# A change to a kernel

A Trainium2 kernel in Tile. Each change is traced through the code before it is run; then its result is given, and at the end why.

## The inputs

From the reference program:

~~~python
D_MODEL = 2048
BATCH = 1
SEQ = 128
DEPTH = 2
DEC_BATCH = 1
DEC_SEQ = 512
PAST_LEN = 128
GRID_W = 64
D_MIX = D_MODEL
ATT_HEADS = 8
ATT_KV_HEADS = 2
GQA_GROUP = ATT_HEADS // ATT_KV_HEADS
HEAD_DIM = 128
ATT_WIDTH = ATT_HEADS * HEAD_DIM
KV_WIDTH = ATT_KV_HEADS * HEAD_DIM
WINDOW = 128
ATT_BLOCK = 128
ROPE_BASE = 10000.0
HG_HEADS = 4
HG_DK = 128
HG_DV = 128
HG_KW = HG_HEADS * HG_DK
HG_WIDTH = HG_HEADS * HG_DV
HG_CHUNK = 32
GATE_EPS = 1e-6
CV_WIDTH = D_MIX - ATT_WIDTH - HG_WIDTH
CONV_TAPS = 31
SPLITS = (ATT_WIDTH, KV_WIDTH, KV_WIDTH, ATT_WIDTH,
          HG_KW, HG_WIDTH, HG_KW, HG_KW, HG_WIDTH,
          CV_WIDTH, CV_WIDTH, CV_WIDTH)
SPLIT_POINTS = tuple(int(s) for s in np.cumsum(SPLITS)[:-1])
D_IN = int(sum(SPLITS))
ALPHA = float((2 * DEPTH) ** 0.25)
BETA = float((8 * DEPTH) ** -0.25)
NEG = -1e30
kernel_name = "hymba_hgrn2_swa_conformer_dit_step"
F32 = jnp.float32
_drawn_inputs = setup_inputs
def setup_inputs(seed: int = 0) -> dict:
    key = jax.random.key(seed)
    ks = jax.random.split(key, 20)
    def nrm(k, shape, s):
        return s * jax.random.normal(k, shape, F32)
    col_scales = (1.0, 1.0, BETA, 1.0, 1.0, BETA, 1.0, 1.0, 1.0, BETA, 1.0, 1.0)
    col_scale = jnp.concatenate([jnp.full((n,), s, F32) for n, s in zip(SPLITS, col_scales)])
    return {
        "x_prompt": nrm(ks[0], (BATCH, SEQ, D_MODEL), 1.0),
        "x_sample": nrm(ks[1], (DEC_BATCH, DEC_SEQ, D_MODEL), 1.0),
        "cache_k": nrm(ks[2], (DEC_BATCH, DEPTH, PAST_LEN, ATT_KV_HEADS, HEAD_DIM), 1.0),
        "cache_v": nrm(ks[3], (DEC_BATCH, DEPTH, PAST_LEN, ATT_KV_HEADS, HEAD_DIM), 1.0),
        "state_hgrn": nrm(ks[4], (DEC_BATCH, DEPTH, 2, HG_HEADS, HG_DK, HG_DV), 0.5),
        "c": nrm(ks[5], (DEC_BATCH, D_MODEL), 1.0),
        "c_ctx": nrm(ks[6], (D_MODEL,), 1.0),
        "ada_w": nrm(ks[7], (DEPTH, D_MODEL, 3 * D_MODEL), 0.5 * D_MODEL ** -0.5),
        "ada_b": nrm(ks[8], (DEPTH, 3 * D_MODEL), 0.02),
        "w_in": nrm(ks[9], (DEPTH, D_MODEL, D_IN), D_MODEL ** -0.5) * col_scale,
        "w_out": nrm(ks[10], (DEPTH, D_MIX, D_MODEL), BETA * D_MIX ** -0.5),
        "attn_sink": nrm(ks[11], (DEPTH, ATT_HEADS), 0.5),
        "hg_lower_bounds": nrm(ks[12], (2, DEPTH, HG_KW), 0.5),
        "hg_norm_w": 1.0 + nrm(ks[13], (DEPTH, HG_WIDTH), 0.02),
        "conv_w": nrm(ks[14], (DEPTH, CONV_TAPS, CV_WIDTH), CONV_TAPS ** -0.5),
        "conv_b": nrm(ks[15], (DEPTH, CV_WIDTH), 0.02),
        "conv_ln_w": 1.0 + nrm(ks[16], (DEPTH, CV_WIDTH), 0.02),
        "conv_ln_b": nrm(ks[17], (DEPTH, CV_WIDTH), 0.02),
        "ln_w": 1.0 + nrm(ks[18], (DEPTH, D_MODEL), 0.02),
        "ln_b": nrm(ks[19], (DEPTH, D_MODEL), 0.02),
    }
def setup_inputs(seed=0):
    import zlib
    import numpy as np
    out = dict(_drawn_inputs(seed))
    spreads = {}
    factors = {'cache_k': 8.0,
     'cache_v': 8.0,
     'state_hgrn': 8.0,
     'attn_sink': 64.0,
     'hg_norm_w': 53.177,
     'conv_b': 8.0,
     'conv_ln_w': 188.657,
     'conv_ln_b': 186.12}
    for name, (base, spread) in spreads.items():
        noise = np.random.default_rng([zlib.crc32(name.encode()), seed]).standard_normal(out[name].shape)
        drawn = base * np.exp(spread * noise) if base else spread * noise
        out[name] = __import__('jax').numpy.asarray(drawn.astype(out[name].dtype))
    for name, factor in factors.items():
        out[name] = (out[name] * factor).astype(out[name].dtype)
    return out
~~~

## The kernel

This version passes the check below. Parts that the changes do not touch are left out, as marked.

~~~python
import numpy as np
from collections import deque
from contextlib import ExitStack
import concourse.bass as bass
import concourse.tile as tile
from concourse import mybir
from concourse._compat import with_exitstack
F32 = mybir.dt.float32
F32R = mybir.dt.float32r
BF16 = mybir.dt.bfloat16
U8 = mybir.dt.uint8
AF = mybir.ActivationFunctionType
ALU = mybir.AluOpType
AX = mybir.AxisListType
P = 128
D = 2048
KT = 16
T = 640
TT = 5
DEPTH = 2
ALPHA = float((2 * DEPTH) ** 0.25)
SC = 128.0 ** -0.5
CLAMP = 1.0 - 1e-6
NEG = -1e30
TAPS = 31
UW = 15 + 128 + 15 + 512 + 15
AW = 128 + 15 + 512
SLOT = 688
OFF = {"aq": 0, "ak": 1024, "av": 1280, "ag": 1536, "hq": 2560, "hi": 3072, "hff": 3584,
       "hfb": 4096, "hgate": 4608, "ca": 5120, "cb": 5632, "cgate": 6144}
NTILES = ([(n, j) for j in range(4) for n in ("hff", "hfb", "hi", "hq")]
# ... lines 32 to 36 left out
NN = len(NTILES)
LO0, LO1 = (0, 1, 2, 3), ()
RY = 2
NDV = 1408
W0 = 4
WN = (0, 3, 4)
CY = 5
RWO = 1.0
WKEEP = 3
FL = 3
HF = 3
WLA, WLH = 3, 3
LNA = 4
QY = 3
NPW = 3
# ... lines 52 to 54 left out
AY = 2
LNI = 2
LNP = ((1, 3), (1, 3), (), (), ())
GROUPS = [(0, 512), (512, 512), (1024, 512), (1536, 256), (1792, 256)]
SM = {}
# ... lines 60 to 64 left out
SMW = _o
ADAD = [(0, 2), (1, 1), (1, 0), (1, 2)]
RATE = ((1.0, 0.85, 0.5, 1.2), (0.5, 0.5, 0.0, 0.8))
BLOCK = object()
class Free:
    def __init__(self, items):
        self.f = deque(items)
    def get(self):
        while not self.f:
            yield BLOCK
        return self.f.popleft()
    def put(self, *xs):
        self.f.extend(xs)
class Slots(Free):
    def __init__(self, pool, name, n, w, dt=F32):
        super().__init__(f"{name}{i}" for i in range(n))
        self.pool, self.w, self.dt = pool, w, dt
        self.cur, self.tag = {}, {}
    def take(self, dt=None):
        t, dt = self.f.popleft(), dt or self.dt
        if t not in self.cur or self.cur[t][0] != dt:
            ap = self.pool.tile([P, self.w], dt, name=t)
            self.cur[t] = (dt, ap)
            self.tag[ap.tensor.name] = t
        return self.cur[t][1]
    def get(self, dt=None):
        while not self.f:
            yield BLOCK
        return self.take(dt)
    def getn(self, *dts):
        while len(self.f) < len(dts):
            yield BLOCK
        return [self.take(dt) for dt in dts]
    def put(self, *xs):
        self.f.extend(self.tag[x.tensor.name] for x in xs)
def cap(ap, off, dims):
    return bass.AP(tensor=ap.tensor, offset=ap.offset + off, ap=[ap.ap[0]] + [list(d) for d in dims])
@with_exitstack
def trunk(ctx: ExitStack, tc: tile.TileContext, A: dict):
    nc = tc.nc
    act, dve, pool, pe, sync = nc.scalar, nc.vector, nc.gpsimd, nc.tensor, nc.sync
    sb = ctx.enter_context(tc.tile_pool(name="sb", bufs=1))
    psp = ctx.enter_context(tc.tile_pool(name="psp", bufs=1, space=bass.MemoryType.PSUM))
    drp = ctx.enter_context(tc.tile_pool(name="drp", bufs=1, space=bass.MemoryType.DRAM))
    ctx.enter_context(tc.manual_schedule())
    def new(name, shape, dt=F32):
        return sb.tile(shape, dt, name=name)
    HH = new("HH", [P, TT, KT, P], F32R)
    HL = new("HL", [P, TT, KT, P], F32R)
    RAW = Slots(sb, "raw", 8, 512)
    WH = Slots(sb, "wh", 16, 512, F32R)
    S = Slots(sb, "s", 9, SLOT)
# ... lines 117 to 135 left out
    ATS = [new(f"ats{i}", [P, 4]) for i in range(4)]
    bst = [new(f"bst{i}", [P, 8, 6]) for i in range(5)]
    mv = [new(f"mv{i}", [P, 4]) for i in range(2)]
    zt = [psp.tile([P, 1024], F32, name=f"z{i}") for i in range(2)]
    mb = [psp.tile([P, 512], F32, name=f"m{i}") for i in range(4)]
    ZP = Free(zt)
    M = Free(mb)
    crow = drp.tile([8, 2, 256], F32, name="crow")
    gsc = drp.tile([2, 2, D], F32, name="gsc")
    n0 = drp.tile([T, D], F32, name="n0")
    def region(name, side, tiles):
        p = tc.alloc_tile_pool(name=name, bufs=1, side=side, reuse_waits="tile")
        def make(n, w, dt=F32):
            return p.tile([P, w], dt, name=name + n)
        return p, make, {n: make(n, w) for n, w in tiles}
    SIDE = ("left", "right")
    HGT = (("kt", 2 * T), ("gg", 2 * T), ("q", T), ("v", T))
    outs, hgr, ar = {}, {}, {}
    mix = {}
    def open_layer(l):
        outs[l] = region(f"o{l}", "left", [(f"h{j}", T) for j in range(4)])
        for j in range(4):
            mix[l, 8 + j] = outs[l][2][f"h{j}"]
        for st in range(2):
            hgr[l, st] = region(f"h{l}{st}", SIDE[st], HGT)
    def open_att(l, g):
        st = hgset[l, 2 + g]
        hgr[l, st][0].release()
        p, make, _ = region(f"a{l}{g}", SIDE[st], ())
        ar[l, g] = (p, make, {"k": make("k", T, F32R), "v": make("v", T, F32R), "qa": make("qa", 1024, F32R),
                              "qb": make("qb", 1024, F32R), "op": make("op", 512)})
    def close_layer(l):
        for p in (ar[l, 0], ar[l, 1], outs[l]):
            p[0].release()
    sync.dma_start(out=sm, in_=A["small"])
    sync.dma_start(out=ident, in_=A["ident"])
    pool.memset(scanm, 1.0)
    pool.tensor_copy(ones, scanm[:, 0:P])
    pool.memset(scanm[:, 0:T:128], 0.0)
    zd = {0: Zd.take()}
    pool.memset(zd[0], 0.0)
    pool.memset(eps5, 1e-5)
    pool.memset(eps6, 1e-6)
    scs = S.take()
    scond = scs[:, 0:512].rearrange("p (k c) -> p k c", c=32)
    pool.memset(scs[:, 0:512], 0.0)
    act.activation(scond[:, :, 0:2], sm[:, SM["cond"]:SM["cond"] + 32].rearrange("p (k c) -> p k c", c=2), AF.Silu)
    crs = S.take()
    sync.dma_start(out=crs[0:16, 0:256], in_=A["condr"])
    act.activation(crs[0:16, 0:256], crs[0:16, 0:256], AF.Silu)
    pool.dma_start(out=crow.rearrange("a c k -> (a c) k"), in_=crs[0:16, 0:256])
    S.put(crs)
    def zput(z):
        if isinstance(z, tuple):
            M.put(*z)
        else:
            ZP.put(z)
    def load_consts():
        sync.dma_start(out=cos, in_=A["cos"])
        sync.dma_start(out=sin, in_=A["sin"])
        for t, n, w in ((amask, "amask", 640), (cmask, "cmask", 128)):
            s = S.take()
            sync.dma_start(out=s[:, 0:w], in_=A[n])
            dve.tensor_copy(t, s[:, 0:w])
            S.put(s)
    active = []
    flags = set()
    def wait(*fs):
        while not all(f in flags for f in fs):
            yield BLOCK
    adaq = deque()
    hold = set()
    KEEP = [0]
    credit = [0.0]
    def pump_ada():
        while adaq:
            try:
                return next(adaq[0]) is not BLOCK
            except StopIteration:
                adaq.popleft()
        return False
    def pump(n, rate=0.0):
        credit[0] += rate
        while credit[0] >= 1.0:
            credit[0] -= 1.0
            pump_ada()
        steps = 0
        for g in list(active):
            if steps >= n:
                break
            try:
                if next(g) is not BLOCK:
                    steps += 1
            except StopIteration:
                active.remove(g)
                steps += 1
        return steps
    def pump_until(cond):
        while not cond():
            if pump(1) == 0 and not pump_ada() and not cond():
                raise RuntimeError("blocked")
    def split(hi, lo, src, lo_eng=None, hi_eng=None):
        if hi_eng:
            hi_eng.tensor_copy(hi, src)
        else:
            act.copy(hi, src)
        (lo_eng or dve).tensor_tensor(lo, src, hi.bitcast(F32), op=ALU.subtract)
    def split_add(hi, lo, r):
        act.copy(hi, r)
        act.activation(lo, hi.bitcast(F32), AF.Copy, scale=-1.0)
        pool.dma_start(out=lo.bitcast(F32), in_=r, accum_op=ALU.add)
    def adab(l, part):
        o = SM["adab"] + 48 * l + 16 * part
        return sm[:, o:o + 16]
    def ada_pe(jobs, raws, after):
        tiles = [(jb, kq) for jb in jobs for kq in range(4)]
        fly = deque()
        nxt = 0
        for (part, nch), kq in tiles:
            while nxt < len(tiles) and raws:
                (p2, n2), k2 = tiles[nxt]
                r = raws.popleft()
                sync.dma_start(out=r, in_=A["adaw0"][p2, n2, k2])
                fly.append(r)
                nxt += 1
                if nxt == W0:
# ... lines 262 to 266 left out
            for g in range(4):
                pe.matmul(bank[32 * g:32 * g + 32, 0:256], lhsT=scond[:, 4 * kq + g, :],
                          rhs=r[:, 256 * g:256 * g + 256], start=(kq == 0), stop=(kq == 3))
            raws.append(r)
            if kq < 3:
                continue
            s = S.take()
            dve.tensor_copy(s[:, 0:256], bank[:, 0:256])
            M.put(bank)
# ... lines 276 to 280 left out
            dve.scalar_tensor_tensor(
                (shf, scl)[part][0][:, 2 * nch:2 * nch + 2, :], tmp, float(part),
                adab(0, part)[:, 2 * nch:2 * nch + 2].unsqueeze(2).to_broadcast([P, 2, 2]), op0=ALU.add, op1=ALU.add)
            M.put(b2)
            S.put(s)
            after(part, nch)
    def ada_dve(l, part):
        pi = ADAD.index((l, part))
        rows, fly = deque(), deque()
        tiles = [(kb, q) for kb in range(8) for q in range(8)]
        nrow = nxt = 0
        for kb, q in tiles:
            while nxt < len(tiles) and len(fly) < (HF if hold else FL):
                if fly and len(RAW.f) <= KEEP[0]:
                    break
                r = yield from RAW.get()
                sync.dma_start(out=r, in_=A["adawD"][pi, tiles[nxt][0], tiles[nxt][1]])
                fly.append(r)
                nxt += 1
            if nrow <= kb or (nrow <= min(kb + 1, 7) and q == 4):
                t = yield from S.get()
                sync.dma_start(out=t[:, 0:512], in_=crow[nrow].rearrange("c k -> (c k)").partition_broadcast(P))
                rows.append(t)
                nrow += 1
            yield
            r = fly.popleft()
            for n in range(2):
                if n:
                    yield
                for c in range(2):
                    o = 2 * (2 * q + n) + c
                    dve.scalar_tensor_tensor(junk, r[:, 256 * n:256 * n + 256], 1.0, rows[0][:, 256 * c:256 * c + 256],
                                             op0=ALU.mult, op1=ALU.mult, accum_out=aacc[:, kb, o:o + 1])
            RAW.put(r)
            if q == 7:
                S.put(rows.popleft())
        yield
        b = adab(l, part).unsqueeze(2).to_broadcast([P, KT, 2])
        t = yield from S.get()
        gT = t[:, 32:64].rearrange("p (c k) -> p c k", c=2)
# ... lines 321 to 324 left out
        if part == 2:
# ... lines 326 to 331 left out
            M.put(b2)
            act.dma_start(out=gsc[l].rearrange("c (k p) -> (c k) p", p=P), in_=t[0:32, 128:256])
        S.put(t)
        flags.add(("ada", l, part))
    xq = deque()
    def load_x0(k):
        s = S.take()
        act.dma_start(out=s[:, 0:T], in_=A["xT"][:, k, :])
        xq.append(s)
    def build_h0(k):
        s = xq.popleft()
        for c, (a, b) in enumerate(((0, 128), (128, 640))):
            dve.tensor_scalar(s[:, a:b], s[:, a:b], scl[0][:, k, c:c + 1], shf[0][:, k, c:c + 1],
                              op0=ALU.mult, op1=ALU.add)
        v = s[:, 0:T].rearrange("p (a b) -> p a b", b=P)
        split(HH[:, :, k, :], HL[:, :, k, :], v)
        S.put(s)
        if k + 6 < KT:
            load_x0(k + 6)
# ... lines 351 to 360 left out
    CH = (slice(0, 384), slice(384, T))
    def psum_part(hi, lo):
        out = []
        for c in CH:
            b = yield from M.get()
            n = c.stop - c.start
            pe.matmul(b[:, 0:n], lhsT=ones, rhs=hi[:, c], start=True, stop=False)
            pe.matmul(b[:, 0:n], lhsT=ones, rhs=lo[:, c], start=False, stop=True)
            out.append((c, b[:, 0:n], b))
        return out
    HGS = Free([0, 1])
    hgset = {}
    lock = {"hg": Free([0]), "att": Free([0]), "conv": Free([0])}
    def hv(*st):
        t = hgr[st][2]
        return t["kt"], t["gg"], t["q"], t["v"]
    def zsb(z):
        return z[:, 256:896]
    def e_hf(l, j, d, z):
# ... lines 380 to 393 left out
        if l > 0:
            dve.tensor_scalar(kd, kd, oml[:, d, j:j + 1], None, op0=ALU.mult)
        dve.tensor_scalar(u, kd, CLAMP, None, op0=ALU.min)
        act.activation(u, u, AF.Ln, bias=1.0, scale=-1.0)
        yield
# ... lines 399 to 405 left out
    def to_tokens(vT, v):
        b0 = yield from M.get()
        for c in range(4):
            pe.transpose(b0[:, 128 * c:128 * c + 128], vT[:, 128 * c:128 * c + 128], ident)
        act.copy(v[:, 0:512], b0)
        M.put(b0)
        b1 = yield from M.get()
        pe.transpose(b1[:, 0:128], vT[:, 512:640], ident)
        act.copy(v[:, 512:640], b1[:, 0:128])
        M.put(b1)
# ... lines 416 to 430 left out
    def e_hq(l, j, z):
        yield from wait(("hgset", l, j))
        act.activation(hv(l, hgset[l, j])[2], zsb(z), AF.Silu)
        zput(z)
        flags.add(("hq", l, j))
        yield
    def hg_main(l, j):
# ... lines 438 to 442 left out
        def get(n):
            out = []
            for _ in range(n):
                s = yield from S.get()
                out.append(s)
            return out
        def lev_exp(h, el, er):
            nb = T // (2 * h)
            pool.tensor_tensor(cap(el[:, 0:T], 0, [[h, 2], [2 * h, nb], [1, h]]),
                              cap(GG, h - 1, [[T + 1, 2], [2 * h, nb], [0, h]]),
                              cap(GG, 0, [[T + h, 2], [2 * h, nb], [1, h]]), op=ALU.subtract)
            pool.tensor_tensor(cap(er[:, 0:T], h, [[-h, 2], [2 * h, nb], [1, h]]),
                              cap(GG, h, [[T - h, 2], [2 * h, nb], [1, h]]),
                              cap(GG, h - 1, [[T + 1, 2], [2 * h, nb], [0, h]]), op=ALU.subtract)
            act.activation(el[:, 0:T], el[:, 0:T], AF.Exp)
            act.activation(er[:, 0:T], er[:, 0:T], AF.Exp)
        def lev_mul(h, el, er):
            nb = T // (2 * h)
            o = cap(el[:, 0:T], 0, [[h, 2], [2 * h, nb], [1, h]])
            dve.tensor_tensor(o, o, cap(Kt, 0, [[T + h, 2], [2 * h, nb], [1, h]]), op=ALU.mult)
            dve.scalar_tensor_tensor(er[:, 0:T], er[:, 0:T], SC, q, op0=ALU.mult, op1=ALU.mult)
        def compact(bank, slot, L, R):
            for c in range(TT):
                for b in range(4):
                    o = 128 * c + 32 * b
                    pe.matmul(bank[32 * b:32 * b + 32, 160 * slot + 32 * c:160 * slot + 32 * c + 32],
                              lhsT=L[:, o:o + 32], rhs=R[:, o:o + 32], start=True, stop=True)
        def cpred(half, bank):
            dve.copy_predicated(
                zd[0][:, 320 * half:320 * half + 320].rearrange("p (a c b) -> p a c b", a=2, c=TT),
                cmask[:, 64 * half:64 * half + 64].rearrange("p (a b) -> p a b", a=2).unsqueeze(2)
                .to_broadcast([P, 2, TT, 32]),
                bank[:, 0:320].rearrange("p (a c b) -> p a c b", a=2, c=TT))
        e0, e1 = yield from get(2)
        lev_exp(64, e0, e1)
# ... lines 478 to 488 left out
        def dst(c):
            return bc[:, 0:128] if c == 0 else bl[:, 128 * (c - 1):128 * c]
        for c in range(TT):
            pe.matmul(dst(c), lhsT=e0[:, 128 * c:128 * c + 128], rhs=e1[:, 128 * c:128 * c + 128],
                      start=True, stop=True)
        for c in range(TT):
            for b in range(2):
                o = 128 * c + 64 * b
# ... lines 497 to 520 left out
        def base_exp(d, a, b):
            g = GG[:, T * d:T * d + T]
            dve.tensor_tensor(a[:, 0:T].rearrange("p (n i) -> p n i", i=8), g.rearrange("p (n i) -> p n i", i=8),
                              cap(g, 3, [[8, 80], [0, 8]]), op=ALU.subtract)
            act.activation(b[:, 0:T], a[:, 0:T], AF.Exp, scale=-1.0)
            act.activation(a[:, 0:T], a[:, 0:T], AF.Exp)
        def base_mul(d, a, b):
            dve.tensor_tensor(b[:, 0:T], b[:, 0:T], Kt[:, T * d:T * d + T], op=ALU.mult)
            dve.scalar_tensor_tensor(a[:, 0:T], a[:, 0:T], SC, q, op0=ALU.mult, op1=ALU.mult)
# ... lines 530 to 549 left out
        for b in range(4):
            r = slice(32 * b, 32 * b + 32)
            pool.tensor_copy(At[r, 0:T].rearrange("p (c x) -> p c x", c=TT)[:, :, r],
                             Cd[r, :].rearrange("p (c x) -> p c x", c=TT))
        S.put(cd)
        kf, kb = yield from get(2)
# ... lines 556 to 609 left out
        for c in range(4):
            o = bl[:, 128 * c:128 * c + 128]
            x = slice(128 * c, 128 * c + 128)
            y = slice(128 * c + 128, 128 * c + 256)
            pe.matmul(o, lhsT=v[:, y], rhs=At[:, y], start=True, stop=False)
            pe.matmul(o, lhsT=sf[:, x], rhs=qf[:, x], start=False, stop=False)
# ... lines 616 to 646 left out
    def ld_cache(l):
        yield from wait(("hgdone", l, 2))
        s = yield from S.get()
        act.dma_start(out=s[:, 256:512], in_=A["cv"][l])
        kvres[l] = s
        flags.add(("cache", l))
    def rope(s, r, lat, cs, sn):
        rv = lat(r)
        for b in range(4):
            act.dma_start(out=rv[32 * b:32 * b + 32], in_=lat(s)[32 * (b ^ 1):32 * (b ^ 1) + 32])
        yield
        dve.tensor_tensor(lat(s), lat(s), cs, op=ALU.mult)
        pool.tensor_tensor(rv, rv, sn, op=ALU.mult)
        yield
        dve.tensor_tensor(lat(s), lat(s), rv, op=ALU.add)
        S.put(r)
        yield
    def e_ak(l, g, z):
# ... lines 665 to 670 left out
        def lat(t):
            return cap(t, 0, [[384, 2], [1, 256]])
# ... lines 673 to 678 left out
        else:
            yield from wait(("hgdone", l, 3))
            Zd.put(zd[0])
            kl = zd[0] = Zd.take(F32R)
        klo[l, g] = kl
        split(ar[l, g][2]["k"], kl[:, 0:T], s[:, 0:T])
# ... lines 685 to 688 left out
    def e_av(l, g, z):
# ... lines 690 to 696 left out
        V = ar[l, g][2]["v"]
# ... lines 698 to 713 left out
    def half(a, h):
        return a[2]["qa" if h % 4 < 2 else "qb"][:, 512 * (h % 2):512 * (h % 2) + 512]
    def pq(l, h):
        return ar[l, h // 4][2]["op"][:, 128 * (h % 4):128 * (h % 4) + 128]
# ... lines 718 to 732 left out
    def att(l):
        Pt, PT, ob = {}, {}, {}
        cs = kvres[l]
        PTF = []
        for _ in range(4):
            w = yield from WH.get()
            PTF.append(w)
        PF = []
        for i in range(AL2 + 1):
            w = yield from (WH if i < NPW else RAW).get(F32)
            PF.append(w)
        PW, PR = PF[:NPW], PF[NPW:]
        U = (1, 2, 3, 4, 0)
        shared = {}
        def blocks(i):
            return ((0, 1, 2), (0, 1, 2, 3), (1, 2, 3, 4), (2, 3, 4))[i]
        def vblock(g, x):
            c = 4 if x == 2 else x if x < 2 else x - 1
            return tuple(t[:, 128 * c:128 * c + 128] for t in (ar[l, g][2]["v"], vlo[l, g]))
        def width(u):
            return 128 if u == 0 else 128 * len(blocks(u - 1))
        def s1(h, u):
            g = h // 4
# ... lines 756 to 787 left out
            if u == 4:
                flags.add(("scored", l, h))
            if u == 4 and h >= 4:
                S.put(qlo.pop((l, h)))
            if u == 4 and h == 3:
                S.put(klo.pop((l, 0)))
        def s1b(h, u):
            w = width(u)
            p = Pt[h, u]
            ts = ATS[(2 * U.index(u) + h % 2) % 4]
            dve.tensor_tensor(ts[:, 1:2], ts[:, 1:2], ts[:, 2:3], op=ALU.add)
            dve.reciprocal(ts[:, 3:4], ts[:, 1:2])
            dve.tensor_scalar(p[:, 0:w], p[:, 0:w], ts[:, 3:4], None, op0=ALU.mult)
        def s2(h, u):
            ps = [Pt.pop((h - 1, u)), Pt.pop((h, u))]
# ... lines 803 to 811 left out
            for x in range(0, n, 2):
# ... lines 813 to 819 left out
                split(hi[:, 0:256 * m], lo[:, 0:256 * m], b[:, 0:256 * m])
                out.append((hi, lo))
                M.put(b)
            PF.extend(ps)
            PT[h, u] = out
        def s3(h, u):
            g = h // 4
            if u == 0:
# ... lines 828 to 832 left out
                M.put(b)
                PF.append(cell)
                flags.add(("mix", l, h - 1))
                flags.add(("mix", l, h))
            else:
# ... lines 838 to 844 left out
                for y, x in enumerate(bl):
                    vh, vl = vblock(g, x)
                    ph, pl = (t[:, 256 * (y % 2):256 * (y % 2) + 256] for t in pt[y // 2])
                    for n_, (v_, p_) in enumerate(((vh, ph), (vh, pl), (vl, ph))):
                        pe.matmul(o, lhsT=v_, rhs=p_, start=(y == 0 and n_ == 0), stop=(y == len(bl) - 1 and n_ == 2))
                if i % 2:
                    if i == 1:
# ... lines 852 to 857 left out
                for t in pt:
                    PTF.extend(t)
                if u == 4 and h == 3:
                    S.put(vlo[l, 0])
        todo = deque((h + a, u) for h in range(0, 8, 2) for u in U for a in range(2))
        pipe = deque([None] * (AL3 + 1))
        while todo or any(pipe):
            nu = None
            if todo:
                h = todo[0][0] | 1
# ... lines 868 to 874 left out
            for d, z in ((AL3, False), (AL2 + 1, True)):
                if pipe[d] and pipe[d][0] % 2 and (pipe[d][1] == 0) == z:
                    yield from s3(*pipe[d])
            if pipe[AL2] and pipe[AL2][0] % 2:
                yield from s2(*pipe[AL2])
            if pipe[0]:
# ... lines 881 to 886 left out
        Zd.put(zd[0])
        zd[0] = Zd.take()
        pool.memset(zd[0], 0.0)
        WH.put(*PTF)
        RAW.put(*PR)
        WH.put(*PW)
        hold.discard(0)
        S.put(kvres[l], vlo[l, 1])
        flags.add(("attdone", l))
    convs = {}
    def e_cb(l, j, z):
        s = yield from S.get()
        act.activation(s[:, 0:T], zsb(z), AF.Sigmoid)
        zput(z)
        convs[l, j] = s
        flags.add(("cb", l, j))
        yield
# ... lines 904 to 929 left out
    def conv_ln(l):
        yield from wait(*[("cacc", l, j) for j in range(4)], ("attdone", l))
        acc = [convs[l, j] for j in range(4)]
        segs = ((slice(0, 128), slice(0, 128)), (slice(128, T), slice(143, T + 15)))
        r = yield from S.get()
        r2 = yield from S.get()
        for j in range(4):
            mix[l, 12 + j] = ar[l, j // 2][1]("kv"[j % 2], T)
        def total(parts):
            for d, a_ in parts:
                pool.tensor_tensor(r[:, d], acc[0][:, a_], acc[1][:, a_], op=ALU.add)
                dve.tensor_tensor(r2[:, d], acc[2][:, a_], acc[3][:, a_], op=ALU.add)
            dve.tensor_tensor(r[:, 0:T], r[:, 0:T], r2[:, 0:T], op=ALU.add)
        def summed():
            hi, lo = yield from S.getn(F32R, F32R)
            split(hi[:, 0:T], lo[:, 0:T], r[:, 0:T])
            for _ in range(CY):
                yield
            bs = yield from psum_part(hi, lo)
            S.put(hi, lo)
            return bs
# ... lines 951 to 964 left out
        yield
        total(((slice(0, T), slice(0, T)),))
        S.put(*acc, r2)
        for _ in range(CY):
# ... lines 969 to 984 left out
    def e_gate(l, k, z):
        s = yield from S.get()
        act.activation(s[:, 0:T], zsb(z), AF.Silu)
        zput(z)
        yield
        yield from wait(("mix", l, k))
        eng = dve if k >= 14 else pool
        if k < 8:
            pool.tensor_tensor(pq(l, k), pq(l, k), s[:, 0:128], op=ALU.mult)
        eng.tensor_tensor(mix[l, k], mix[l, k], s[:, 128:T] if k < 8 else s[:, 0:T], op=ALU.mult)
        S.put(s)
        flags.add(("gated", l, k))
    def evac(l, name, j, z):
        if name in ("hff", "hfb"):
            return e_hf(l, j, 0 if name == "hff" else 1, z)
        if name in ("ag", "hgate", "cgate"):
            return e_gate(l, j + {"ag": 0, "hgate": 8, "cgate": 12}[name], z)
        return {"hi": e_hi, "hq": e_hq, "ak": e_ak, "av": e_av, "aq": e_aq, "cb": e_cb, "ca": e_ca}[name](l, j, z)
    wraw = {}
    def w_load1(l, i, c):
        pump_until(lambda: RAW.f)
        r = RAW.take()
        sync.dma_start(out=r, in_=A["win"][l, i, c])
        wraw[l, i, c] = r
    def w_load(l, i):
        for c in range(4):
            w_load1(l, i, c)
    wsp = {}
    def w_split(l, i, c, lo_eng=None, hi_eng=None):
        pump_until(lambda: len(WH.f) >= 2)
        hi, lo = WH.take(), WH.take()
        r = wraw.pop((l, i, c))
        if lo_eng == "dma":
            split_add(hi, lo, r)
        else:
            split(hi, lo, r, lo_eng, hi_eng)
        wsp[l, i, c] = (hi, lo)
        RAW.put(r)
    oraw = {}
    osp = {}
    OT = [(gi, q) for gi, (n0c, w) in enumerate(GROUPS) for q in range(KT * w // 512)]
    def o_load(l, t):
        pump_until(lambda: RAW.f)
        r = RAW.take()
        sync.dma_start(out=r, in_=A["wout"][l, t])
        oraw[l, t] = r
    def o_split(l, t):
        pump_until(lambda: len(WH.f) >= 2)
        hi, lo = WH.take(), WH.take()
        r = oraw.pop((l, t))
        split_add(hi, lo, r)
        osp[l, OT[t][0], OT[t][1]] = (hi, lo)
        RAW.put(r)
    def mm(l, i, z, ks, halves):
        za, zb = (z[0][:, 256:512], z[1][:, 0:384]) if isinstance(z, tuple) else (z[:, 256:512], z[:, 512:896])
        za = za.rearrange("p (a b) -> p a b", b=P)
        zb = zb.rearrange("p (a b) -> p a b", b=P)
        for k in ks:
            hi, lo = wsp[l, i, k // 4]
            o = 128 * (k % 4)
            wh, wl = hi[:, o:o + 128], lo[:, o:o + 128]
            for n_, (w_, h_) in enumerate(((wh, HH), (wh, HL), (wl, HH))):
                st_, sp_ = (k == 0 and n_ == 0), (k == KT - 1 and n_ == 2)
                if 0 in halves:
                    pe.matmul(za, lhsT=w_, rhs=h_[:, 0:2, k, :], start=st_, stop=sp_)
                if 1 in halves:
                    pe.matmul(zb, lhsT=w_, rhs=h_[:, 2:5, k, :], start=st_, stop=sp_)
    NS = 3
    zs = [zt[0], zt[1], (mb[2], mb[3])]
    M.f = deque(mb[0:2])
    ZP.f.clear()
    for k in range(6):
        load_x0(k)
    def start_mm(n):
        for i in range(NS):
            mm(0, i, zs[i], (2 * n, 2 * n + 1), (0, 1))
            if n % 2:
                WH.put(*wsp.pop((0, i, n // 2)))
    def after0(part, n):
        if part:
            return
        build_h0(2 * n)
        build_h0(2 * n + 1)
        if n % 2 == 0:
            for i in range(NS):
                w_split(0, i, n // 2)
        for c in range(1, 4):
            if n == WN[c - 1]:
                for i in range(NS):
                    w_load1(0, i, c)
        if n == 7:
            w_load(0, NS)
            for c in range(4):
                w_split(0, NS, c)
            w_load(0, NS + 1)
        if n > 0:
            start_mm(n - 1)
    xp, _, xt = region("x", "left", [(str(i), 1024) for i in range(10)])
    ada_pe([(p, n) for n in range(8) for p in (1, 0)], deque(xt.values()), after0)
    xp.release()
    open_layer(0)
    S.put(scs)
    start_mm(7)
    load_consts()
    for l in range(DEPTH):
        if l == 0:
            adaq.extend([ada_dve(0, 2), ada_dve(1, 1), ada_dve(1, 0)])
        else:
            adaq.append(ada_dve(l, 2))
        active.append(ld_cache(l))
        def enqueue(i, z):
            name, j = NTILES[i]
            active.append(evac(l, name, j, z))
            if name == "hq":
                active.append(hg_main(l, j))
            if name == "aq" and j == 0:
                active.append(att(l))
            if name == "ca" and j == 3:
                active.append(conv_ln(l))
        first = NS if l == 0 else 2
        wnext = 4 * (first + 2)
        def ahead(i, c):
            nonlocal wnext
            m = 4 * (i + 1) + c
            if i + 1 < NN:
                w_split(l, i + 1, c, "dma")
            else:
                o_split(l, c)
            while wnext <= m + (WLH if 0 in hold else WLA):
                if wnext < 4 * NN:
                    w_load1(l, wnext // 4, wnext % 4)
                else:
                    o_load(l, wnext - 4 * NN)
                wnext += 1
        for i in range(first):
            enqueue(i, zs[i] if l == 0 else zt[i])
        for i in range(first, NN):
            pump_until(lambda: ZP.f)
            z = ZP.f.popleft()
            if i == HOLD0:
                hold.add(0)
            rate = RATE[l][0 if i < 20 else 1 if i < 32 else 2 if i < 45 else 3]
            for c in range(4):
                mm(l, i, z, (4 * c, 4 * c + 1), (0, 1))
                pump(3, rate)
                mm(l, i, z, (4 * c + 2, 4 * c + 3), (0, 1))
                WH.put(*wsp.pop((l, i, c)))
                ahead(i, c)
                pump(3, rate)
            enqueue(i, z)
        for k in range(KT):
            pump_until(lambda: ("gated", l, k) in flags)
            if k < 8 and k % 4 == 0:
                pump_until(lambda: all(("gated", l, k + i) in flags for i in range(4)))
                split(HH[:, 0, k:k + 4, :], HL[:, 0, k:k + 4, :],
                      ar[l, k // 4][2]["op"].rearrange("p (a b) -> p a b", b=P))
            t0 = 1 if k < 8 else 0
            split(HH[:, t0:, k, :], HL[:, t0:, k, :], mix[l, k].rearrange("p (a b) -> p a b", b=P))
        pump_until(lambda: not active)
        pump_until(lambda: ("ada", l, 2) in flags)
        close_layer(l)
        yp, _, yt = region(f"y{l}", "left", [("y", TT * D)])
        Y = yt["y"].rearrange("p (t n) -> p t n", t=TT)
        xsrc = A["xr"] if l == 0 else n0
        for tt in range(TT):
            pool.dma_start(out=Y[:, tt, :], in_=xsrc[128 * tt:128 * tt + 128, :])
        zh = [z[:, h:h + 512] for z in zt for h in (0, 512)]
        banks = deque(zh + mb)
        def rows(gi):
            n0c, w = GROUPS[gi]
            out = []
            for c in range(2):
                s = S.take()
                sync.dma_start(out=s[:, 0:w], in_=gsc[l, c, n0c:n0c + w].partition_broadcast(P))
                out.append(s)
            if l > 0:
                ab = []
                for nm in ("lnw_r", "lnb_r"):
                    s = S.take()
                    sync.dma_start(out=s[:, 0:w], in_=A[nm][l - 1, n0c:n0c + w].partition_broadcast(P))
                    ab.append(s)
                yv = Y[:, :, n0c:n0c + w]
                for s, op in zip(ab, (ALU.mult, ALU.add)):
                    pool.tensor_tensor(yv, yv, s[:, 0:w].unsqueeze(1).to_broadcast([P, TT, w]), op=op)
                S.put(*ab)
                if gi == 3:
                    pool.tensor_scalar(yv, yv, ALPHA, None, op0=ALU.mult)
            return out
        def y_gate(gi, tt, b, gb):
            w = GROUPS[gi][1]
            t = S.take()
            dve.tensor_tensor(t[:, 0:w], b[:, 0:w], gb[0 if tt == 0 else 1][:, 0:w], op=ALU.mult)
            return t
        def y_add(gi, tt, t):
            n0c, w = GROUPS[gi]
            y = Y[:, tt, n0c:n0c + w]
            if last and gi == 3:
                pool.tensor_tensor(y, y, t[:, 0:w], op=ALU.add)
            else:
                dve.scalar_tensor_tensor(y, y, ALPHA, t[:, 0:w], op0=ALU.mult, op1=ALU.add)
            for c in range(n0c // 256, (n0c + w) // 256):
                dve.bn_stats(bst[tt][:, c, :], Y[:, tt, 256 * c:256 * c + 256])
            S.put(t)
        last = l + 1 == DEPTH
        def affine_consts():
            lw = sm[:, SM["lnw"] + 16 * l:SM["lnw"] + 16 * l + 16].unsqueeze(2).to_broadcast([P, KT, 2])
            lbb = sm[:, SM["lnb"] + 16 * l:SM["lnb"] + 16 * l + 16].unsqueeze(2).to_broadcast([P, KT, 2])
            tmp = S.take()
            tv = tmp[:, 0:32].rearrange("p (k c) -> p k c", c=2)
            dve.tensor_tensor(tv, scl[l + 1], lbb, op=ALU.mult)
            dve.tensor_tensor(shf[l + 1], shf[l + 1], tv, op=ALU.add)
            dve.tensor_tensor(scl[l + 1], scl[l + 1], lw, op=ALU.mult)
            S.put(tmp)
        def ln_stat(tt):
            m_ = mv[tt % 2]
            dve.bn_aggr(m_[:, 0:2], bst[tt])
            act.activation(m_[:, 2:3], m_[:, 1:2], AF.Sqrt, bias=eps5)
            dve.reciprocal(m_[:, 3:4], m_[:, 2:3])
            return m_
        def ln_neg(tt, m_):
            nb = ATS[tt % 4]
            dve.scalar_tensor_tensor(nb[:, 0:1], m_[:, 0:1], -1.0, m_[:, 3:4], op0=ALU.mult, op1=ALU.mult)
            return nb
        def ln_norm(tt):
            m_ = ln_stat(tt)
            nb = ln_neg(tt, m_)
            y = Y[:, tt, 0:NDV]
            dve.tensor_scalar(y, y, m_[:, 0:1], m_[:, 3:4], op0=ALU.subtract, op1=ALU.mult)
            y = Y[:, tt, NDV:]
            act.activation(y, y, AF.Identity, bias=nb[:, 0:1], scale=m_[:, 3:4])
        def ln_next(tt):
            sync.dma_start(out=n0[128 * tt:128 * tt + 128, :], in_=Y[:, tt, :])
            c = 0 if tt == 0 else 1
            for q in range(4):
                b = banks.popleft()
                for i in range(4):
                    k = 4 * q + i
                    pe.transpose(b[:, 128 * i:128 * i + 128], Y[:, tt, 128 * k:128 * k + 128], ident)
                s = S.take()
                for i in range(4):
                    k = 4 * q + i
                    sc, sh = scl[l + 1][:, k, c:c + 1], shf[l + 1][:, k, c:c + 1]
                    x = slice(128 * i, 128 * i + 128)
                    if i < LNA:
                        act.activation(s[:, x], b[:, x], AF.Identity, bias=sh, scale=sc)
                    else:
                        dve.tensor_scalar(s[:, x], b[:, x], sc, sh, op0=ALU.mult, op1=ALU.add)
                banks.append(b)
                split(HH[:, tt, 4 * q:4 * q + 4, :].rearrange("p a b -> p (a b)"),
                      HL[:, tt, 4 * q:4 * q + 4, :].rearrange("p a b -> p (a b)"), s[:, 0:512],
                      pool if q in LNP[tt] else None, dve)
                S.put(s)
                yield
        def ln_out(tt):
            m_ = ln_stat(tt)
            dst = A["yp"] if tt == 0 else A["ys"][128 * (tt - 1):128 * tt, :]
            nb = ln_neg(tt, m_)
            nd = 2 if tt < TT - 1 else 3
            for q in (3, 0, 1, 2) if nd == 3 else (3, 0, 2, 1):
                y = Y[:, tt, 512 * q:512 * q + 512]
                if q >= nd:
                    act.activation(y, y, AF.Identity, bias=nb[:, 0:1], scale=m_[:, 3:4])
                    pool.tensor_tensor(y, y, fin[0][q], op=ALU.mult)
                    pool.tensor_tensor(y, y, fin[1][q], op=ALU.add)
                else:
                    dve.scalar_tensor_tensor(y, y, m_[:, 0:1], fin[0][q], op0=ALU.subtract, op1=ALU.mult)
                    dve.scalar_tensor_tensor(y, y, m_[:, 3:4], fin[1][q], op0=ALU.mult, op1=ALU.add)
                sync.dma_start(out=dst[:, 512 * q:512 * q + 512], in_=y)
        nload = wnext - 4 * NN
        nsplit = 4
        NO = len(OT)
        KEEP[0] = WKEEP
        def feed():
            nonlocal nload, nsplit
            while len(WH.f) >= 2 and nsplit < nload:
                o_split(l, nsplit)
                nsplit += 1
            while nload < NO and RAW.f and nload - nsplit < 5:
                o_load(l, nload)
                nload += 1
        feed()
        gnext = None
        for gi, (n0c, w) in enumerate(GROUPS[:-1]):
            gb = gnext or rows(gi)
            bs = [banks.popleft() for _ in range(TT)]
            kper = 512 // w
            for k0 in range(0, KT, 2):
                for tts, k in [(p, k) for p in ((range(3), range(3, TT)) if k0 == 0 else (range(TT),))
                               for k in (k0, k0 + 1)]:
                    hi, lo = osp[l, gi, k // kper]
                    o = w * (k % kper)
                    for tt in tts:
                        for n_, (h_, w_) in enumerate(((HH, hi), (HH, lo), (HL, hi))):
                            pe.matmul(bs[tt][:, 0:w], lhsT=h_[:, tt, k, :], rhs=w_[:, o:o + w],
                                      start=(k == 0 and n_ == 0), stop=(k == KT - 1 and n_ == 2))
                    if TT - 1 in tts:
                        if k % kper == kper - 1:
                            WH.put(*osp.pop((l, gi, k // kper)))
                            feed()
                        pump(1, RWO)
                if k0 == 8 and last:
                    gnext = rows(gi + 1)
            ts = [y_gate(gi, tt, bs[tt], gb) for tt in range(TT)]
            for tt in range(TT):
                y_add(gi, tt, ts[tt])
            banks.extend(bs)
            S.put(*gb)
        gi = len(GROUPS) - 1
        w = GROUPS[gi][1]
        gb = gnext or rows(gi)
        if last:
            cells = [RAW.take() for _ in range(8)]
            fin = [cells[0:4], cells[4:8]]
            for f, nm in zip(fin, ("lnw_r", "lnb_r")):
                for q in range(4):
                    sync.dma_start(out=f[q], in_=A[nm][l, 512 * q:512 * q + 512].partition_broadcast(P))
        else:
            pump_until(lambda: not adaq)
            affine_consts()
            w_load(l + 1, 0)
            w_load(l + 1, 1)
            obank = [mb[0], zh[1], zh[3], zh[1], zh[3]]
            banks = deque(mb[1:] + mb[:1])
        for tt in range(TT):
            b = banks.popleft() if last else obank[tt]
            for k in range(KT):
                hi, lo = osp[l, gi, k // 2]
                o = w * (k % 2)
                for n_, (h_, w_) in enumerate(((HH, hi), (HH, lo), (HL, hi))):
                    pe.matmul(b[:, 0:w], lhsT=h_[:, tt, k, :], rhs=w_[:, o:o + w],
                              start=(k == 0 and n_ == 0), stop=(k == KT - 1 and n_ == 2))
                if tt == TT - 1 and k % 2:
                    WH.put(*osp.pop((l, gi, k // 2)))
                    if not last and k < 8:
                        w_split(l + 1, 0, k // 2, pool if k // 2 in LO0 else None, pool)
            t = y_gate(gi, tt, b, gb)
            if last:
                banks.append(b)
            y_add(gi, tt, t)
            if last:
                ln_out(tt)
            else:
                g = ln_next(tt - 1) if tt > 0 else iter(())
                for _ in range(LNI):
                    next(g, None)
                ln_norm(tt)
                for _ in g:
                    pass
        S.put(*gb)
        if not last:
            mm(l + 1, 0, zt[0], range(KT), (0,))
            g = ln_next(TT - 1)
            for c in range(4):
                w_split(l + 1, 1, c, pool if c in LO1 else None, pool)
                next(g, None)
            next(g, None)
            yp.release()
            open_layer(l + 1)
            mm(l + 1, 1, zt[1], range(KT), (0,))
            w_load(l + 1, 2)
            w_load(l + 1, 3)
            for i in range(2):
                for c in range(4):
                    mm(l + 1, i, zt[i], range(4 * c, 4 * c + 4), (1,))
                    WH.put(*wsp.pop((l + 1, i, c)))
            for c in range(4):
                w_split(l + 1, 2, c, pool if c % 2 else None)
            ZP.f.clear()
            M.f = deque(mb)
            KEEP[0] = 0
        else:
            yp.release()
def pack(i):
    f = np.float32
    ac = np.ascontiguousarray
    a = {}
    xs = np.concatenate([i["x_prompt"][0], i["x_sample"][0]], 0)
    a["xr"] = ac(xs)
    a["xT"] = ac(xs.reshape(T, KT, P).transpose(2, 1, 0))
    w = np.asarray(i["w_in"])
    cols = np.concatenate([np.arange(OFF[n] + 128 * j, OFF[n] + 128 * j + 128) for n, j in NTILES])
    w = w[:, :, cols].reshape(DEPTH, 4, 4, P, NN, P)
    a["win"] = ac(w.transpose(0, 4, 1, 3, 2, 5)).reshape(DEPTH, NN, 4, P, 512)
    wo = np.asarray(i["w_out"])
    tiles = []
    for n0c, wd in GROUPS:
        kper = 512 // wd
        t = wo[:, :, n0c:n0c + wd].reshape(DEPTH, KT // kper, kper, P, wd)
        tiles.append(t.transpose(0, 1, 3, 2, 4).reshape(DEPTH, KT // kper, P, 512))
    a["wout"] = ac(np.concatenate(tiles, 1))
    aw = np.asarray(i["ada_w"])
    a0 = aw[0].reshape(4, 4, P, 3, 8, 256)[:, :, :, 0:2]
    a["adaw0"] = ac(a0.transpose(3, 4, 0, 2, 1, 5)).reshape(2, 8, 4, P, 1024)
    ad = np.stack([aw[l][:, D * p:D * p + D].reshape(8, 256, 8, 2, P) for l, p in ADAD])
    a["adawD"] = ac(ad.transpose(0, 1, 3, 5, 4, 2)).reshape(4, 8, 8, P, 512)
    a["lnw_r"] = ac(i["ln_w"])
    a["lnb_r"] = ac(i["ln_b"])
    a["ckT"] = ac(np.asarray(i["cache_k"])[0].transpose(0, 3, 2, 1)).reshape(DEPTH, P, 256)
    a["cv"] = ac(i["cache_v"][0]).reshape(DEPTH, P, 256)
    a["st"] = ac(np.asarray(i["state_hgrn"])[0].transpose(0, 3, 1, 2, 4))
    s = np.zeros((P, SMW), f)
    def put(n, v):
        v = np.asarray(v).reshape(P, -1)
        s[:, SM[n]:SM[n] + v.shape[1]] = v
    def ch(v, n):
        return np.asarray(v).reshape(DEPTH, n, P).transpose(2, 0, 1)
# ... lines 1391 to 1407 left out
    inv = (np.float32(10000.0) ** (-np.arange(32, dtype=f) / np.float32(32))).astype(f)
    pos = np.where((p < 64)[:, None], (t // 64)[None], (t % 64)[None]).astype(f)
    ang = (pos * inv[p % 32][:, None]).astype(f)
    a["cos"] = np.cos(ang).astype(f)
    a["sin"] = (np.sin(ang) * np.where((p % 64) < 32, -1, 1)[:, None]).astype(f)
    m = np.zeros((P, 640), f)
    b = np.arange(P)
    m[:, 128:256] = np.where(b[None] >= p[:, None], 0, NEG)
    m[:, 384:512] = np.where(b[None] <= p[:, None], 0, NEG)
    a["amask"] = m
    si = (p % 32)[:, None]
    ti = np.arange(32)[None]
    same16, same8 = (si // 16 == ti // 16), (si // 8 == ti // 8)
    cm = np.stack([~same16, same16 & ~same8, same8 & (ti >= si), same8 & (ti <= si)], 1)
    a["cmask"] = cm.reshape(P, 128).astype(f)
    return a
OUTS = {"yp": (P, D), "ys": (512, D), "nk": (DEPTH, 2, P, P), "nv": (DEPTH, 2, P, P), "ns": (DEPTH, 2, 4, P, P)}
def kernel(**inputs):
# ... lines 1426 to 1429 left out
    A = {k: nc.dram_tensor(k, v.shape, mybir.dt.from_np(v.dtype), kind="ExternalInput").ap() for k, v in arrays.items()}
    for k, s in OUTS.items():
        A[k] = nc.dram_tensor(k, s, F32, kind="ExternalOutput").ap()
    with tile.TileContext(nc) as tc:
        trunk(tc, A)
    r = run_bass_kernel_spmd(nc, [arrays], core_ids=[0]).results[0]
    nk = np.ascontiguousarray(r["nk"].transpose(0, 3, 1, 2))[None]
    nv = np.ascontiguousarray(r["nv"].transpose(0, 2, 1, 3))[None]
    return (r["yp"].reshape(1, P, D), r["ys"].reshape(1, 512, D), nk, nv, r["ns"].reshape(1, DEPTH, 2, 4, P, P))
~~~

## The check

Each version is built for the chip and then run in the instruction-level simulator with its race detector on. The run must end, and the outputs must be finite and agree with the reference within bounds. A version can fail by a data race, a semaphore race, a deadlock, NaN or inf, wrong values, a read of memory that it has not written, or a refusal by the build. The simulator fills memory that was never written with NaN and refuses most reads of bytes that still belong to an earlier tile. Tile gives a tile its slot at its first write; tiles of one tag take their slots in the order in which the code first writes them, while other ready work may be reordered; a deadlock over slots is found when the kernel is built.

## Change 1, to the kernel above

~~~diff
--- before.py
+++ after.py
@@ -1132,6 +1132,19 @@
                 ahead(i, c)
                 pump(3, rate)
             enqueue(i, z)
+        nload = wnext - 4 * NN
+        nsplit = 4
+        NO = len(OT)
+        KEEP[0] = WKEEP
+        def feed(deep=8):
+            nonlocal nload, nsplit
+            while len(WH.f) >= 2 and nsplit < nload and deep > 0:
+                o_split(l, nsplit)
+                nsplit += 1
+                deep -= 1
+            while nload < NO and RAW.f and nload - nsplit < 5:
+                o_load(l, nload)
+                nload += 1
         for k in range(KT):
             pump_until(lambda: ("gated", l, k) in flags)
             if k < 8 and k % 4 == 0:
@@ -1140,16 +1153,20 @@
                       ar[l, k // 4][2]["op"].rearrange("p (a b) -> p a b", b=P))
             t0 = 1 if k < 8 else 0
             split(HH[:, t0:, k, :], HL[:, t0:, k, :], mix[l, k].rearrange("p (a b) -> p a b", b=P))
+            if k >= 4 and k % 2:
+                pump(4)
+                feed(1)
         pump_until(lambda: not active)
         pump_until(lambda: ("ada", l, 2) in flags)
         close_layer(l)
         yp, _, yt = region(f"y{l}", "left", [("y", TT * D)])
         Y = yt["y"].rearrange("p (t n) -> p t n", t=TT)
         xsrc = A["xr"] if l == 0 else n0
-        for tt in range(TT):
+        def load_y(tt):
             pool.dma_start(out=Y[:, tt, :], in_=xsrc[128 * tt:128 * tt + 128, :])
         zh = [z[:, h:h + 512] for z in zt for h in (0, 512)]
-        banks = deque(zh + mb)
+        free = [t[:, h:h + 512] for t in zt if t.tensor.name != z.tensor.name for h in (0, 512)]
+        banks = deque(mb + free + [z[:, h:h + 512] for h in (0, 512)])
         def rows(gi):
             n0c, w = GROUPS[gi]
             out = []
@@ -1250,18 +1267,6 @@
                     dve.scalar_tensor_tensor(y, y, m_[:, 0:1], fin[0][q], op0=ALU.subtract, op1=ALU.mult)
                     dve.scalar_tensor_tensor(y, y, m_[:, 3:4], fin[1][q], op0=ALU.mult, op1=ALU.add)
                 sync.dma_start(out=dst[:, 512 * q:512 * q + 512], in_=y)
-        nload = wnext - 4 * NN
-        nsplit = 4
-        NO = len(OT)
-        KEEP[0] = WKEEP
-        def feed():
-            nonlocal nload, nsplit
-            while len(WH.f) >= 2 and nsplit < nload:
-                o_split(l, nsplit)
-                nsplit += 1
-            while nload < NO and RAW.f and nload - nsplit < 5:
-                o_load(l, nload)
-                nload += 1
         feed()
         gnext = None
         for gi, (n0c, w) in enumerate(GROUPS[:-1]):
@@ -1282,6 +1287,8 @@
                             WH.put(*osp.pop((l, gi, k // kper)))
                             feed()
                         pump(1, RWO)
+                if gi == 0 and k0 in (4, 6, 8, 10, 12):
+                    load_y(k0 // 2 - 2)
                 if k0 == 8 and last:
                     gnext = rows(gi + 1)
             ts = [y_gate(gi, tt, bs[tt], gb) for tt in range(TT)]
~~~

### Trace

1. Diff hunk by hunk.
- Hunk 1: `nload`, `nsplit`, `NO`, `KEEP[0] = WKEEP` and `feed` move ahead of the gated-split loop. `feed` gains `deep`, a cap on splits per call. It touches `RAW` and `WH` slots, `oraw` and `osp`.
- Hunk 2: in the gated loop, `pump(4)` and `feed(1)` run for odd k from 5.
- Hunk 3: the five loads into `Y` become `load_y(tt)`, no longer called there. `banks` becomes `mb + free + halves of z`.
- Hunk 4: the old `feed` block is removed, while the bare `feed()` call stays.
- Hunk 5: `load_y(k0 // 2 - 2)` is called in group 0 at k0 = 4, 6, 8, 10, 12.

2. Hunk 1: are the counters right at the new place? `ahead` ends with m = 4*NN + 3 and advances `wnext` past m + 3, if `WLA` = `WLH` = 3, so `wnext` = 4*NN + 7. That gives `nload` = 7. The calls `o_split(l, c)` for c = 0..3 have run, so `nsplit = 4`. Tiles 4, 5 and 6 are in `oraw`. Nothing between the new place and the old one changes `wnext`, so the values agree. `nonlocal` binds the names of `trunk`, which are assigned before the first call.

3. Hunk 2: can the earlier calls starve a generator of slots? `WH` has 16 slots. After the last `ahead`, `osp` holds 4 tiles of 2, which is 8. `att` holds 4 in `PTF` and NPW = 3 in `PW`, which makes 15, so while `att` lives `len(WH.f) >= 2` is false and `feed(1)` splits nothing. `att` took these slots before any ("mix", l, k < 8) flag, so it no longer asks for more. After `WH.put(*PTF)` and `WH.put(*PW)`, eight slots are free and at most one split follows per call.

4. `RAW` has 8 slots. `nload - nsplit < 5` bounds outstanding output loads at 5, so once `att` has returned `PR`, at least 3 remain for `ada_dve`. `pump_until(lambda: ("ada", l, 2) in flags)` therefore can advance. `conv_ln` as printed takes only `S`. `e_ca` is left out, so its slots cannot be counted. No starvation follows from the printed lines.

5. Does an early `o_split` disturb live data? It takes slots that were put back, and a dtype change makes a new tile under the same name in `take`. It writes neither `HH` nor `HL`. The `split` calls in the gated loop write those after every `mm` of the layer. This closes.

6. Hunk 3, `banks`: what is `z` there? The list comprehension for `zh` has its own scope, so the outer `z` is the last `ZP.f.popleft()`, one of `zt`. Then `free` is the two halves of the other tile, and the final list the two halves of `z`. With `mb` that is 4 + 2 + 2 = 8 distinct banks of 2 KiB. `.tensor.name` is used on tiles by `Slots.take` as well.

7. Rotation of the banks: group 0 takes positions 0–4, group 1 takes 5, 6, 7, 0, 1, group 2 takes 2–6, and group 3 takes 7, 0, 1, 2, 3. Each is put back only after `y_gate` has been issued for it. In layer 0, `obank` then names `mb[0]`, used by group 3 and read by its `y_gate`, issued earlier. Each accumulation has its own bank and `start=(k == 0 and n_ == 0)`. The Trainium skill says such a first matmul clears the bits of the whole bank on its quadrants, and no second open group shares the bank. Tile orders accesses of one tile. No bank is doubled.

8. Could an active generator still hold a bank? `pump_until(lambda: not active)` precedes. The ada jobs left in layer 0 are parts 1 and 0, and the printed `M.put(b2)` is under `part == 2`; lines 321 to 324 are left out. No fault is shown.

9. Hunk 5, indices: k0 = 4 gives 0, 6 gives 1, 8 gives 2, 10 gives 3 and 12 gives 4, so all five row blocks are loaded once. In layer 0 the first uses of `Y` are in `y_add` after the k0 loop, at `scalar_tensor_tensor(y, y, ALPHA, ...)`. These follow the loads. Layer 0's `rows` skips the `if l > 0` part. Layer 0 closes.

10. Layer 1: who touches `Y` before k0 = 4? At gi = 0, `gnext` is None, so `gb = gnext or rows(gi)` runs `rows(0)` before the k0 loop. With l = 1 it enters `if l > 0`, sets `yv = Y[:, :, 0:512]` and issues `pool.tensor_tensor(yv, yv, s..., op=op)` with multiply, then add. Formerly the five loads from `n0` came earlier in program order. Now `yt["y"]` is a fresh tile of region `y1`, and no line writes it before that multiply.

11. Can an ordering rule save it? Tile's dependencies follow the order in which instructions are traced, so the read of `yv` has no producer to wait for; `load_y(0)` is traced later and is held behind these accesses as a later writer. The multiply reads all five row blocks, 512 columns each, of never-written bytes or bytes left by released tiles. `n0`'s contents cannot be in SBUF then. This happens on every schedule.

12. A second consequence: `last` is true in layer 1, so `rows(1)` is called at k0 = 8, after `load_y(2)` of the same trip. Blocks 3 and 4 of columns 512:1024 are still unloaded there and are read too. The later loads overwrite columns 0:512 of every block, dropping the layer-0 affine, so values would be wrong even if the read were let through.

13. Other places: hunk 4 leaves `feed()` with `deep=8`, enough for the eight free slots of step 3. The sync and pool DMAs have legal operands, and no new shape appears.

14. Weighing: the slot and bank changes close on the printed lines. The certain fault is the Pool multiply in `rows(0)` of layer 1, reading `Y` before anything has written it. The wrong residual comes later. The forecast is a failure by a read of unwritten memory.

Verdict before the run: it reads memory that it has not written, or goes out of bounds (chance of passing: 3 in 100).

### Result

The version read memory that it had not written, or went out of bounds.

~~~text
RuntimeError: Attempt to read data for sbuf tensor y1y_19721 (id: 225) accessed memory that's potentially conflicting with
  - y0y_9491 (line 149, id: 155)
  - o1h0_11476 (line 149, id: 157)
  - o1h3_11479 (line 149, id: 160)
  - a10op_13963 (line 149, 
~~~

## Trying a fix

Steps 10 and 12 found it: `y1y_19721` (id 225) is layer 1's `Y`, read before its loads; y0y_9491 (155), o1h0_11476 (157), o1h3_11479 (160) and a10op_13963 held those bytes. The list is cut. Both early `rows` calls must follow `load_y(4)`, preserving deferred loads.

~~~diff
--- before.py
+++ after.py
@@ -1271,5 +1271,5 @@
         gnext = None
         for gi, (n0c, w) in enumerate(GROUPS[:-1]):
-            gb = gnext or rows(gi)
+            gb = gnext or (None if last and gi == 0 else rows(gi))
             bs = [banks.popleft() for _ in range(TT)]
             kper = 512 // w
@@ -1290,5 +1290,6 @@
                 if gi == 0 and k0 in (4, 6, 8, 10, 12):
                     load_y(k0 // 2 - 2)
-                if k0 == 8 and last:
+                if k0 == (12 if gi == 0 else 8) and last:
+                    gb = gb or rows(gi)
                     gnext = rows(gi + 1)
             ts = [y_gate(gi, tt, bs[tt], gb) for tt in range(TT)]
~~~

In layer 1, `rows(0)` and `rows(1)` now follow all five loads, and `gb` is first needed after the k0 loop. `S` peaks at 2 + 4 = 6 slots in the calls, then 2 + 2 + 5 = 9 during `y_gate`, its full count as before. The multiply and add still precede `y_add`. What remains is a later fault in layer 1 that the early stop hid, perhaps in the new bank order, but none is seen. Chance of passing: 90 in 100.

The patched version passed the check.

The run confirms the ordering cause and that the bank and slot changes pass with it; the patched version was not run on a chip. The patch cures the fault: `rows(0)` and `rows(1)` read `Y` after all five loads. It also moves the row-constant DMAs later in program order, which the fault did not require. The deferred loads stay. The printed code shows no other place to mend.

## Why change 1 failed

A read waits for a writer only if that writer is traced before it, and most reads of bytes that still belong to an earlier tile are refused; the first half is how Tile orders traced accesses, the second the stated check. Before the change all five loads were traced ahead of `rows`, which protected its multiply.

A chip would be harmed (not run): by the code, the later loads overwrite columns 0:512 with plain `n0`, so the `ln_w`/`ln_b` affine of layer 0 is lost.

The trace in hindsight. The forecast was right. Steps 10 and 11 decided it, and step 12's second early read holds as well. Three side remarks are false, and none bears on the verdict. Step 1 counts five hunks where the diff prints four: its hunks 2 and 3 are one. Step 4 says that `conv_ln` takes only `S`, but its `summed` calls `psum_part`, which takes banks by `M.get()`; it is right only that no `RAW` or `WH` slot is taken in the printed lines. Step 11 says that `n0`'s contents cannot be in SBUF, but the message lists the tile from which `n0` was written among the owners of the bytes; the read is refused all the same. Recounted: `nload` 7; eight banks, groups at 0–4, then 5, 6, 7, 0, 1, then 2–6, then 7, 0–3; loads 0–4 at k0 = 4 to 12. In the patched version `load_y(4)`, `rows(0)` and `rows(1)` follow one another in the trip k0 = 12. Step 3 leans on `AL2`, and steps 4 and 8 lean on other lines left out. The slot and bank changes stay in the patched version, which settles those doubts for the simulator only.

To carry over. When loads are moved later inside a loop, list every read of the destination in each layer's branch, including helpers such as `rows` called before the loop and prefetched within it, and check that each follows the loads of the bytes that it reads; here `rows` reads all five row blocks, so the last load decides.
